# A change to a kernel

A Trainium2 kernel in raw Bass. Each change is traced through the code before it is run; then its result is given, and at the end why.

## The inputs

From the reference program:

~~~python
D_MODEL = 1024
BATCH = 1
SEQ = 1024
DEPTH = 1
CHUNK = 64
Q_BLOCK = 128
SB_HEADS = 8
SB_HEAD_DIM = 64
SB_WIDTH = SB_HEADS * SB_HEAD_DIM
CA_HEADS = 8
CA_HEAD_DIM = 64
CA_WIDTH = CA_HEADS * CA_HEAD_DIM
CA_LEFT_CHUNKS = 8
CA_BAND = (CA_LEFT_CHUNKS + 1) * CHUNK
CA_PAD = CA_LEFT_CHUNKS * CHUNK
REL_CLIP = 128
N_REL = 2 * REL_CLIP + 1
IN_COLS = 3 * SB_WIDTH + 3 * CA_WIDTH + 2 * D_MODEL
PEER_HEADS = 8
PEER_N_KEYS = 128
PEER_N_EXPERTS = PEER_N_KEYS * PEER_N_KEYS
PEER_QUERY_DIM = 256
PEER_HALF = PEER_QUERY_DIM // 2
PEER_TOPK = 16
PEER_TOKEN_BLOCK = 128
RMS_EPS = 1e-6
NEG_INF = -1e30
kernel_name = "hybrid_stickbreak_chunkattn_peer"
_drawn_inputs = setup_inputs
def setup_inputs(seed: int = 0) -> dict:
    key = jax.random.key(seed)
    ks = jax.random.split(key, 16)
    f32 = jnp.float32
    nrm = lambda k, shape, s: jax.random.normal(k, shape, f32) * s
    return {
        "x": nrm(ks[0], (BATCH, SEQ, D_MODEL), 1.0),
        "norm_mix": 1.0 + nrm(ks[1], (DEPTH, D_MODEL), 0.02),
        "w_in": nrm(ks[2], (DEPTH, D_MODEL, IN_COLS), D_MODEL ** -0.5),
        "w_sb_proj": nrm(ks[3], (DEPTH, SB_WIDTH, D_MODEL), SB_WIDTH ** -0.5),
        "w_ca_proj": nrm(ks[4], (DEPTH, CA_WIDTH, D_MODEL), CA_WIDTH ** -0.5),
        "ca_rel_bias": nrm(ks[5], (DEPTH, CA_HEADS, N_REL), 0.5),
        "w_out": nrm(ks[6], (DEPTH, D_MODEL, D_MODEL), D_MODEL ** -0.5),
        "norm_ffn": 1.0 + nrm(ks[7], (DEPTH, D_MODEL), 0.02),
        "peer_w_query": nrm(ks[8], (DEPTH, D_MODEL, PEER_HEADS * PEER_QUERY_DIM), D_MODEL ** -0.5),
        "peer_sub_keys": nrm(ks[9], (DEPTH, PEER_HEADS, 2, PEER_N_KEYS, PEER_HALF), PEER_HALF ** -0.5),
        "peer_u": nrm(ks[10], (DEPTH, PEER_N_EXPERTS, D_MODEL), D_MODEL ** -0.5),
        "peer_v": nrm(ks[11], (DEPTH, PEER_N_EXPERTS, D_MODEL), 0.5),
        "norm_final": 1.0 + nrm(ks[12], (D_MODEL,), 0.02),
    }
def setup_inputs(seed=0):
    import zlib
    import numpy as np
    out = dict(_drawn_inputs(seed))
    spreads = {}
    factors = {}
    for name, (base, spread) in spreads.items():
        noise = np.random.default_rng([zlib.crc32(name.encode()), seed]).standard_normal(out[name].shape)
        drawn = base * np.exp(spread * noise) if base else spread * noise
        out[name] = __import__('jax').numpy.asarray(drawn.astype(out[name].dtype))
    for name, factor in factors.items():
        out[name] = (out[name] * factor).astype(out[name].dtype)
    return out
~~~

## The kernel

This version passes the check below. Parts that the changes do not touch are left out, as marked.

~~~python
from contextlib import ExitStack
import concourse.bass as bass
from concourse import mybir
ALU = mybir.AluOpType
ACT = mybir.ActivationFunctionType
F32 = mybir.dt.float32
I32 = mybir.dt.int32
U32 = mybir.dt.uint32
AX_X = mybir.AxisListType.X
P = 128
D = 1024
S = 1024
NB = S // P
NC = D // P
HD = 64
HEADS = 8
WIDTH = HEADS * HD
NCT = WIDTH // P
HALF = 512
# ... lines 20 to 22 left out
LOWEST = -3.0e38
# ... lines 24 to 27 left out
PH = 8
NK = 128
NS = 2 * PH
TOPK = 16
NEXP = NK * NK
EXP_AND_LN = 6
NSEL = PH * TOPK
def normalise_and_project(nc, x, norm_mix, w_in, rel_reversed, ident, hT, qkT_dram, v_dram, ext_dram, bias_dram):
    XR = 4
    NW = 3
    with ExitStack() as ctx:
        def sb(name, shape, dt=F32):
            return ctx.enter_context(nc.sbuf_tensor(name, shape, dt))
        def sem(name):
            return ctx.enter_context(nc.semaphore(name))
# ... lines 43 to 55 left out
        turned = ctx.enter_context(nc.psum_tensor("turned", [P, 2, NC, P], F32))
        acc = ctx.enter_context(nc.psum_tensor("proj_acc", [P, 4, HALF], F32))
# ... lines 58 to 155 left out
        def _(pe):
            def turn(i):
                for j in range(XR):
                    pe.wait_ge(x_scaled, XR * i + j + 1)
                    pe.wait_ge(h_set, XR * i + j - 1 if j >= 2 or not isinstance(i, int) else 0)
                    for c in range(NC):
                        mm = nc.tensor.transpose(turned[:, j % 2, c, :], xs[:, j, c * P:(c + 1) * P], ident[:, :])
# ... lines 163 to 166 left out
            for a in range(2):
                for n in range(NW):
                    for u in range(UNITS):
# ... lines 170 to 174 left out
                        for c in range(NC):
# ... lines 176 to 181 left out
                            mm = nc.tensor.matmul(acc[:, u % 4, :], lhs, rhs, start=(c == 0), stop=(c == NC - 1))
                        mm.then_inc(acc_full, 1)
def stick_breaking(nc, qkT_dram, v_dram, neg_suffix, neg_ones, ident, masked, oT_dram):
    LARGE = 30.0
    SLOTS = 6
    AHEAD = 4
    STEPS = [(t, j, max(0, j - 4 * t) * P) for t in range(2) for j in range(4 * t + 3, -1, -1)]
    NSTEP = 2 * len(STEPS)
    step = [(h, *STEPS[i]) for i in range(len(STEPS)) for h in range(2)]
    LAST = [n for n, (h, t, j, c0) in enumerate(step) if j == 0]
    with ExitStack() as ctx:
        def sb(name, shape, dt=F32):
            return ctx.enter_context(nc.sbuf_tensor(name, shape, dt))
        def sem(name):
            return ctx.enter_context(nc.semaphore(name))
# ... lines 197 to 209 left out
        wts_set, wts_used, o_set, o_copied = sem("sb_wts"), sem("sb_wts_used"), sem("sb_o"), sem("sb_copied")
# ... lines 211 to 215 left out
        def _(sp):
            def turn(i):
                for h in range(2):
                    sp.wait_ge(wts_used, NSTEP * i)
                    row = i * P + h * HD
# ... lines 221 to 227 left out
        def _(pool):
            nc.gpsimd.memset(zeros[:, :], 0.0).then_inc(zeros_set, 1)
            pool.wait_ge(zeros_set, 1)
            def turn(i):
                for n, (h, t, j, c0) in enumerate(step):
                    first = j == 4 * t + 3
# ... lines 234 to 257 left out
        def _(pe):
            def scores(i, n):
# ... lines 260 to 264 left out
                mm = nc.tensor.matmul(z[:, n % SLOTS, c0:], qk[:, h, 1, j * P:(j + 1) * P],
                                      qk[:, h, 0, t * HALF + c0:(t + 1) * HALF], start=True, stop=True)
                if diag:
                    mm = nc.tensor.matmul(z[:, n % SLOTS, c0:c0 + P], ident[:, :], masked[:, :], start=False, stop=True,
                                          skip_group_check=True)
                mm.then_inc(z_set, 1)
            def after(i, n):
                h, t, j, c0 = step[n]
                pe.wait_ge(soft_set, NSTEP * i + n + 1)
                mm = nc.tensor.matmul(z[:, n % SLOTS, c0:], neg_suffix[:, :], soft[:, n % SLOTS, c0:],
                                      start=False, stop=True, skip_group_check=True)
                if j < 4 * t + 3:
                    old = max(0, j + 1 - 4 * t) * P
                    pe.wait_ge(total_set, TOTALS * i + adds_before(n - 1))
                    mm = nc.tensor.matmul(z[:, n % SLOTS, old:], neg_ones[:, :], total[:, h, old:],
                                          start=False, stop=True, skip_group_check=True)
                mm.then_inc(after_set, 1)
            def values(i, n):
# ... lines 283 to 286 left out
                mm = nc.tensor.matmul(o[:, h, c0:], v[:, h, j, :], wts[:, n % SLOTS, c0:],
# ... lines 288 to 304 left out
        def _(act):
            def log_part(i, n):
                h, t, j, c0 = step[n]
                act.wait_ge(low_set, NSTEP * i + n + 1)
                s = low[:, n % SLOTS, c0:]
                nc.scalar.activation(s, s, ACT.Exp).then_inc(exp_set, 1)
                act.wait_ge(exp_set, NSTEP * i + n + 1)
                nc.scalar.activation(s, s, ACT.Ln, bias=1.0).then_inc(log_set, 1)
            def weights(i, n):
                h, t, j, c0 = step[n]
# ... lines 315 to 317 left out
                nc.scalar.activation(wts[:, n % SLOTS, c0:], z[:, n % SLOTS, c0:], ACT.Exp).then_inc(wts_set, 1)
# ... lines 319 to 330 left out
        def _(dve):
            def limit(i, n):
                h, t, j, c0 = step[n]
                dve.wait_ge(z_set, NSTEP * i + n + 1)
                nc.vector.tensor_single_scalar(low[:, n % SLOTS, c0:], z[:, n % SLOTS, c0:], LARGE, ALU.min).then_inc(low_set, 1)
            def softplus(i, n):
                h, t, j, c0 = step[n]
# ... lines 338 to 341 left out
            def copy_out(i, k):
                n = LAST[k]
                h, t, j, c0 = step[n]
# ... lines 345 to 364 left out
def chunk_attention(nc, qkT_dram, v_dram, ident, bias_dram, oT_dram):
    SLOTS = 2
    step = [(h, qb, min(qb, 4) + 1) for qb in range(NB) for h in range(2)]
    NSTEP = len(step)
    PAIRS = HEADS // 2
    with ExitStack() as ctx:
        def sb(name, shape, dt=F32):
            return ctx.enter_context(nc.sbuf_tensor(name, shape, dt))
        def sem(name):
            return ctx.enter_context(nc.semaphore(name))
        qk = sb("ca_qk", [HD, 2, 2, S])
        v = sb("ca_v", [P, 2, NB, HD])
# ... lines 377 to 380 left out
        mass = sb("ca_mass", [P, 4])
# ... lines 382 to 384 left out
        turned = ctx.enter_context(nc.psum_tensor("ca_turned", [P, 2 * HALF], F32))
# ... lines 386 to 393 left out
        def _(sp):
            def turn(i):
                for h in range(2):
                    sp.wait_ge(o_set, NSTEP * i)
                    row = i * P + h * HD
                    for n in range(2):
                        sp.dma_start(qk[:, h, n, :], qkT_dram[1, n, bass.ds(row, HD), :]).then_inc(head_in[h], 16)
                    sp.dma_start(v[:, h, :, :], v_dram[1, :, bass.ds(row, HD)].rearrange("(b p) d -> p b d", p=P)).then_inc(head_in[h], 16)
# ... lines 402 to 407 left out
        def _(pool):
# ... lines 409 to 412 left out
            def turn(i):
                for n in range(NSTEP):
                    h, qb, nk = step[n]
                    pool.wait_ge(inv_set, NSTEP * i + n + 1)
                    row = prob[:, n % 4, 0:nk * P]
                    nc.gpsimd.tensor_tensor(row, row, inv[:, n % 4:n % 4 + 1].to_broadcast([P, nk * P]), ALU.mult).then_inc(prob_set, 1)
# ... lines 419 to 428 left out
        def _(pe):
            def scores(i, n):
                h, qb, nk = step[n]
# ... lines 432 to 435 left out
                for a in range(0, w, HALF):
                    b = min(w, a + HALF)
                    mm = nc.tensor.matmul(s[:, n % SLOTS, a:b], qk[:, h, 0, qb * P:(qb + 1) * P], qk[:, h, 1, k0 + a:k0 + b],
                                          start=True, stop=True)
                mm.then_inc(s_set, 1)
            def transpose_probs(i, n):
                h, qb, nk = step[n]
                pe.wait_ge(prob_set, NSTEP * i + n + 1)
                pe.wait_ge(probT_set, NSTEP * i + n)
                for b in range(nk):
                    mm = nc.tensor.transpose(turned[:, b * P:(b + 1) * P], prob[:, n % 4, b * P:(b + 1) * P], ident[:, :])
                mm.then_inc(turned_set, 1)
            def values(i, n):
                h, qb, nk = step[n]
# ... lines 450 to 452 left out
                for b in range(nk):
                    mm = nc.tensor.matmul(o[:, h, (qb % 4) * P:(qb % 4 + 1) * P], v[:, h, qb - nk + 1 + b, :], probT[:, n % 2, b, :],
                                          start=(b == 0), stop=(b == nk - 1))
                mm.then_inc(o_set, 1)
            def turn(i):
                for n in range(NSTEP + 3):
                    if n < NSTEP:
                        scores(i, n)
# ... lines 461 to 468 left out
        def _(act):
            def turn(i):
                for n in range(NSTEP + 1):
                    if n < NSTEP:
                        h, qb, nk = step[n]
                        act.wait_ge(neg_set, NSTEP * i + n + 1)
                        nc.scalar.activation(prob[:, n % 4, 0:nk * P], prob[:, n % 4, 0:nk * P], ACT.Exp, bias=neg_top[:, n % 4:n % 4 + 1],
                                             accum_out=mass[:, n % 4:n % 4 + 1]).then_inc(exp_set, 1)
                    if n >= 1:
                        m = n - 1
                        h, qb, nk = step[m]
# ... lines 480 to 487 left out
        def _(dve):
            def biased(i, n):
                h, qb, nk = step[n]
# ... lines 491 to 494 left out
                row = prob[:, n % 4, 0:nk * P]
                nc.vector.tensor_tensor(row, s[:, n % SLOTS, 0:nk * P], bias[:, h, BAND - nk * P:], ALU.add).then_inc(biased_set, 1)
                dve.wait_ge(biased_set, NSTEP * i + n + 1)
                nc.vector.tensor_reduce(neg_top[:, n % 4:n % 4 + 1], row, AX_X, ALU.max, negate=True).then_inc(neg_set, 1)
            def scaled(i, n):
                h, qb, nk = step[n]
                dve.wait_ge(exp_set, NSTEP * i + n + 1)
                nc.vector.reciprocal(inv[:, n % 4:n % 4 + 1], mass[:, n % 4:n % 4 + 1]).then_inc(inv_set, 1)
# ... lines 503 to 521 left out
def gate_and_merge(nc, w_in, w_sb_proj, w_ca_proj, hT, oT_dram, mT_dram):
    GATES = 6 * WIDTH
    with ExitStack() as ctx:
        def sb(name, shape, dt=F32):
            return ctx.enter_context(nc.sbuf_tensor(name, shape, dt))
        def sem(name):
            return ctx.enter_context(nc.semaphore(name))
        oT = sb("oT", [P, 2, NCT, S])
        wg = sb("w_gate", [P, 2, 2, NC, P])
        wp = sb("w_branch", [P, 2, 2, NCT, P])
        gate = sb("gate", [P, 2, 2, HALF])
        part = sb("part", [P, 2, 2, HALF])
        merged = sb("merged", [P, 2, HALF])
        acc = ctx.enter_context(nc.psum_tensor("merge_acc", [P, 2, 4, HALF], F32))
# ... lines 536 to 538 left out
        gate_set, part_set, merged_set = sem("gate_set"), sem("part_set"), sem("merged_set")
        stored = [sem("merge_stored0"), sem("merge_stored1")]
        PAIRS = NC // 2
# ... lines 542 to 546 left out
        def _(sp):
            def turn(i):
                for j in range(2):
                    if not isinstance(i, int):
# ... lines 551 to 560 left out
        def _(pool):
# ... lines 562 to 571 left out
            for u in range(2):
                pool.wait_ge(stored[u], 16 * NC)
        @block.tensor
        def _(pe):
            def turn(i):
                for j in range(2):
                    pe.wait_ge(w_loaded[j], 64 * i + 64)
                    for u in range(2):
                        cols = slice(u * HALF, (u + 1) * HALF)
                        n = 2 * j + u
                        pe.wait_ge(merged_set, 4 * i + n - 1 if n >= 2 else 4 * i)
                        for a in range(2):
                            for c in range(NC):
                                mm = nc.tensor.matmul(acc[:, u, a, :], wg[:, j, a, c, :], hT[:, c, cols], start=(c == 0), stop=(c == NC - 1))
                        mm.then_inc(gates_full, 1)
                        pe.wait_ge(o_in, 32)
                        for a in range(2):
                            for c in range(NCT):
                                mm = nc.tensor.matmul(acc[:, u, 2 + a, :], wp[:, j, a, c, :], oT[:, a, c, cols], start=(c == 0), stop=(c == NCT - 1))
                        mm.then_inc(branches_full, 1)
# ... lines 592 to 595 left out
        def _(act):
            def turn(i):
                for n in range(4):
# ... lines 599 to 601 left out
                    nc.scalar.activation(gate[:, u, :, :], acc[:, u, 0:2, :], ACT.Sigmoid).then_inc(gate_set, 1)
# ... lines 603 to 606 left out
        def _(dve):
            def turn(i):
                for n in range(4):
                    u = n % 2
                    dve.wait_ge(gate_set, 4 * i + n + 1)
                    dve.wait_ge(branches_full, 4 * i + n + 1)
                    dve.wait_ge(merged_set, 4 * i + n - 1 if n >= 2 else 4 * i)
                    nc.vector.tensor_tensor(part[:, u, :, :], gate[:, u, :, :], acc[:, u, 2:4, :], ALU.mult).then_inc(part_set, 1)
                    dve.wait_ge(part_set, 4 * i + n + 1)
                    dve.wait_ge(stored[u], 16 * (2 * i + n // 2))
                    nc.vector.tensor_tensor(merged[:, u, :], part[:, u, 0, :], part[:, u, 1, :], ALU.add).then_inc(merged_set, 1)
            turn(0)
            with dve.Fori(1, PAIRS) as i:
                turn(i)
def route_and_retrieve(nc, x, w_out, norm_ffn, w_query, keysT, expert_u, expert_v, norm_final, ident, mT_dram, out):
# ... lines 622 to 628 stand in the diff
        def sem(name):
            return ctx.enter_context(nc.semaphore(name))
        wo = sb("w_out_sb", [P, NC, D])
        wq = sb("w_query_sb", [P, NC, QG * HALF])
        keys = sb("keys", [P, NS, NK])
        g2 = sb("g2", [P, D])
        gf = sb("gf", [P, D])
        u_rows = sb("u_rows", [P, RU, D])
        v_rows = sb("v_rows", [P, RV, D])
        x1n, x1c = sb("x1_next", [P, D]), sb("x1_now", [P, D])
        h2n, h2c = sb("h2_next", [P, D]), sb("h2_now", [P, D])
        q = sb("query", [P, NS * NK])
        qT = sb("queryT", [P, NS, NK])
# ... lines 642 to 648 stand in the diff
        hot = scores2[:, :, :].rearrange("p a (b i) -> p (a b) i", i=TOPK)
        diag = sb("diag", [P, RV, P])
        tv = sb("top_values", [P, NS, TOPK])
        ti = sb("top_index", [P, NS, TOPK], U32)
        bv = sb("best_values", [P, PH, TOPK])
        bp = sb("best_pos", [P, PH, TOPK], U32)
        bij = sb("best_ij", [P, 2, NSEL], U32)
        eij = sb("expert_ij", [P, 2, NSEL])
        iota = sb("iota", [P, TOPK])
        shifted = sb("shifted", [P, PH, TOPK])
        mass = sb("gate_mass", [P, PH])
        minv = sb("gate_inv", [P, PH])
        gate_n, gate_c = sb("gate_next", [P, NSEL]), sb("gate_now", [P, NSEL])
        idx_n, idx_c = sb("index_next", [P, NSEL], I32), sb("index_now", [P, NSEL], I32)
        dots = sb("dots", [P, NSEL])
        gel = sb("gelu", [P, NSEL])
        wts = sb("expert_wts", [P, NSEL])
        eps = sb("eps2", [P, 1])
        ss, root, rstd = sb("ss2", [P, 1]), sb("root2", [P, 1]), sb("rstd2", [P, 1])
        ssy, rooty, rstdy = sb("ssy", [P, 1]), sb("rooty", [P, 1]), sb("rstdy", [P, 1])
        front = ctx.enter_context(nc.psum_tensor("front", [P, 4, HALF], F32))
        sums = ctx.enter_context(nc.psum_tensor("sums", [P, 2, HALF], F32))
        wo_in = [sem("wo_in0"), sem("wo_in1")]
        g2_in, keys_in, gf_in, eps_set, iota_set = sem("g2_in"), sem("keys_in"), sem("gf_in"), sem("eps2_set"), sem("iota_set")
        m_in, x_in = sem("m_in"), sem("xb_in")
        wq_in = [sem(f"wq_in{i}") for i in range(QG)]
        unit_full, unit_taken = sem("unit_full"), sem("unit_taken")
# ... lines 676 to 682 stand in the diff
        v_free, y_set, ysq_set, yroot_set, yrstd_set, yout_set = (sem("v_free"), sem("y_set"), sem("ysq_set"), sem("yroot_set"),
                                                                  sem("yrstd_set"), sem("yout_set"))
        y_stored, search_passed, pool_passed = sem("y_stored"), sem("search_passed"), sem("pool_passed")
        x_rows = x.rearrange("a (b p) d -> (a b) p d", p=P)
        out_rows = out.rearrange("a (b p) d -> (a b) p d", p=P)
        wq_rows = w_query[0].rearrange("(c p) n -> p c n", p=P)
        def unit(u, b):
            bank = front[:, u % 4, :]
            if u < 2:
                if u == 0:
                    nc.tensor.wait_ge(m_in, 16 * b + 16)
                nc.tensor.wait_ge(unit_taken, 14 * b)
                nc.tensor.wait_ge(wo_in[u], 16)
                for c in range(NC):
                    mm = nc.tensor.matmul(bank, mblk[:, c, :], wo[:, c, u * HALF:(u + 1) * HALF], start=(c == 0), stop=(c == NC - 1))
            elif u < 4:
                nc.tensor.wait_ge(h2_set, b + 1)
# ... lines 700 to 739 stand in the diff
        def search_x1(b, u):
            nc.vector.wait_ge(unit_full, 16 * b + u + 1)
            nc.vector.wait_ge(x_in, 16 * b + 16)
            cols = slice(u * HALF, (u + 1) * HALF)
            nc.vector.tensor_tensor(x1n[:, cols], front[:, u, :], x1n[:, cols], ALU.add).then_inc(x1_set, 1)
        def search_h2(b):
            nc.vector.wait_ge(root_set, b + 1)
# ... lines 747 to 835 stand in the diff
            if s in (UNIT_AT[0] + 2, UNIT_AT[1] + 2):
# ... lines 837 to 866 stand in the diff
                if a == 0:
                    search_block(0)
            sp.dma_start(g2[:, :], norm_ffn.to_broadcast([P, D])).then_inc(g2_in, 16)
            for g in range(QG):
                sp.dma_start(wq[:, :, g * HALF:(g + 1) * HALF], wq_rows[:, :, g * HALF:(g + 1) * HALF]).then_inc(wq_in[g], 16)
            sp.dma_start(keys[:, :, :], keysT).then_inc(keys_in, 16)
            sp.dma_start(gf[:, :], norm_final.rearrange("(a d) -> a d", a=1).to_broadcast([P, D])).then_inc(gf_in, 16)
            with sp.Fori(1, NB) as b:
                search_block(b)
        @block.gpsimd
        def _(pool):
            nc.gpsimd.iota(iota[:, :], [[1, TOPK]], base=0, channel_multiplier=0,
                           allow_small_or_imprecise_dtypes=True).then_inc(iota_set, 1)
            def gather_u(index, col, n, b):
                if b is not None:
                    pool.wait_ge(dot_set, SLOTS * b + n - RU + 1)
                    pool.sem_inc(pool_passed, 1)
                elif n >= RU:
                    pool.wait_ge(dot_set, n - RU + 1)
                pool.indirect_dma_start(u_rows[:, n % RU, :], None, expert_u[0], bass.IndirectOffsetOnAxis(index[:, col:col + 1], 0)).then_inc(u_in[n % RU], 16)
            def gather_v(n, b):
                pool.wait_ge(v_free, SLOTS * b + n + 1)
# ... lines 889 to 908 stand in the diff
            for n in range(TOPK):
                gather_u(idx_n, n, n, None)
            retrieve(0, False)
            with pool.Fori(1, NB - 1) as b:
                retrieve(b, False)
            retrieve(NB - 1, True)
        @block.tensor
        def _(pe):
            pe.sem_inc(v_free, RV)
            for u in range(16):
                unit(u, 0)
            def retrieve(b, last):
                for s in range(SLOTS):
# ... lines 922 to 924 left out
                    pe.wait_ge(v_in[s % RV], 16 * (SLOTS // RV) * b + 16 * (s // RV + 1))
                    for a in range(2):
                        mm = nc.tensor.matmul(sums[:, a, :], diag[:, s % RV, :], v_rows[:, s % RV, a * HALF:(a + 1) * HALF],
                                              start=(s == 0), stop=(s == SLOTS - 1))
                    mm.then_inc(v_free, 1)
                    if not last and unit_at(s) is not None:
                        unit(unit_at(s), b + 1)
            retrieve(0, False)
            with pe.Fori(1, NB - 1) as b:
                retrieve(b, False)
            retrieve(NB - 1, True)
# ... lines 936 to 950 stand in the diff
                act.wait_ge(yout_set, b + 1)
                act.dma_start(out_rows[bass.ds(b, 1)][0] if not isinstance(b, int) else out_rows[b], x1c[:, :]).then_inc(y_stored, 16)
            def retrieve(b, last):
                for s in range(SLOTS):
                    if s % TOPK == 0:
                        act.wait_ge(wts_set, PH * b + s // TOPK + 1)
                    act.wait_ge(v_free, SLOTS * b + s + 1)
# ... lines 958 to 966 stand in the diff
                retrieve(b, False)
            retrieve(NB - 1, True)
            act.wait_ge(y_stored, 16 * NB)
        @block.vector
        def _(dve):
# ... lines 972 to 979 stand in the diff
                nc.vector.tensor_tensor_reduce(row, row, h2, 1.0, 0.0, ALU.mult, ALU.add,
                                               dots[:, n % SLOTS:n % SLOTS + 1]).then_inc(dot_set, 1)
            def weigh(h, gate, b):
                dve.wait_ge(gel_set, PH * b + h + 1)
                hs = slice((h % PH) * TOPK, (h % PH) * TOPK + TOPK)
                if h:
                    dve.wait_ge(diag_set, SLOTS * b + TOPK * (h - PH + 1) if h >= PH else SLOTS * b)
                nc.vector.tensor_tensor(wts[:, hs], gel[:, hs], gate[:, hs], ALU.mult).then_inc(wts_set, 1)
# ... lines 988 to 997 stand in the diff
                    n = s + TOPK
                    if n < SLOTS:
# ... lines 1000 to 1014 stand in the diff
                nc.vector.reciprocal(rstdy[:, :], rooty[:, :]).then_inc(yrstd_set, 1)
# ... lines 1016 to 1023 stand in the diff
            with dve.Fori(1, NB - 1) as b:
                retrieve(b, False)
            retrieve(NB - 1, True)
def constants(nc, ident, neg_suffix, neg_ones, masked):
    with ExitStack() as ctx:
        filled = ctx.enter_context(nc.semaphore("filled"))
        block = ctx.enter_context(nc.Block())
        @block.gpsimd
        def _(pool):
            nc.gpsimd.memset(ident[:, :], 0.0).then_inc(filled, 1)
# ... lines 1034 to 1037 left out
            nc.gpsimd.affine_select(out=ident[:, :], in_=ident[:, :], compare_op=ALU.not_equal, fill=1.0,
# ... lines 1039 to 1043 left out
def program(nc, x, norm_mix, w_in, w_sb_proj, w_ca_proj, rel_reversed, w_out, norm_ffn, w_query, keysT,
# ... lines 1045 to 1053 left out
    with ExitStack() as ctx:
        ident, neg_suffix, neg_ones, masked = (ctx.enter_context(nc.sbuf_tensor(n, [P, P], F32))
                                               for n in ("ident", "neg_suffix", "neg_ones", "masked"))
        constants(nc, ident, neg_suffix, neg_ones, masked)
        with nc.sbuf_tensor("hT", [P, NC, S], F32) as hT:
            normalise_and_project(nc, x, norm_mix, w_in, rel_reversed, ident, hT, qkT_dram, v_dram, ext_dram, bias_dram)
            stick_breaking(nc, qkT_dram, v_dram, neg_suffix, neg_ones, ident, masked, oT_dram)
            chunk_attention(nc, qkT_dram, v_dram, ident, bias_dram, oT_dram)
            gate_and_merge(nc, w_in, w_sb_proj, w_ca_proj, hT, oT_dram, mT_dram)
        route_and_retrieve(nc, x, w_out, norm_ffn, w_query, keysT, expert_u, expert_v, norm_final, ident, mT_dram, out)
_INS = ["x", "norm_mix", "w_in", "w_sb_proj", "w_ca_proj", "ca_rel_bias", "w_out", "norm_ffn", "peer_w_query",
        "peer_sub_keys", "peer_u", "peer_v", "norm_final"]
def kernel(**inputs):
# ... lines 1067 to 1071 left out
    for name in _INS:
# ... lines 1073 to 1075 left out
        if name == "peer_sub_keys":
            a = a[0].transpose(3, 0, 1, 2).reshape(P, NS, NK)
# ... lines 1078 to 1083 left out
~~~

## The check

Each version is built for the chip and then run in the instruction-level simulator with its race detector on. The run must end, and the outputs must be finite and agree with the reference within bounds. A version can fail by a data race, a semaphore race, a deadlock, NaN or inf, wrong values, a read of memory that it has not written, or a refusal by the build. The simulator fills memory that was never written with NaN and refuses most reads of bytes that still belong to an earlier tile.

## Change 1, to the kernel above

~~~diff
--- before.py
+++ after.py
@@ -622,7 +622,10 @@
     RU = 4
     RV = 4
     SLOTS = NSEL
-    QG = PH * 2 * NK // HALF
+    QG = NS * NK // HALF
+    GH = PH // QG
+    GL = NS // QG
+    GE = GH * TOPK
     with ExitStack() as ctx:
         def sb(name, shape, dt=F32):
             return ctx.enter_context(nc.sbuf_tensor(name, shape, dt))
@@ -642,7 +645,7 @@
         scores = sb("scores", [P, NS, NK])
         scores2 = sb("scores2", [P, NS, NK])
         mblk = q[:, 0:D].rearrange("p (c t) -> p c t", t=P)
-        h2T = qT[:, 0:NC, :]
+        h2T = scores2[:, NS - NC:, :]
         junk = scores2[:, 0:NC, :].rearrange("p a n -> p (a n)")
         cand = q[:, :].rearrange("p (h n) -> p h n", h=PH)
         cand2 = qT[:, :, :].rearrange("p (h a) n -> p h (a n)", a=2)
@@ -676,7 +679,7 @@
         x1_set, sq_set, root_set, rstd_set, h2_set = sem("x1_set"), sem("sq2_set"), sem("root2_set"), sem("rstd2_set"), sem("h2_set")
         search = sem("search")
         shift_set, gexp_set, gate_set = sem("shift_set"), sem("gexp_set"), sem("gate_n_set")
-        idx_set, idx_moved, now_set = sem("idx_set"), sem("idx_moved"), sem("now_set")
+        idx_set, idx_moved, gate_moved, now_set = sem("idx_set"), sem("idx_moved"), sem("gate_moved"), sem("now_set")
         u_in = [sem(f"u_in{i}") for i in range(RU)]
         v_in = [sem(f"v_in{i}") for i in range(RV)]
         dot_set, gel_set, wts_set, diag_set = sem("dot_set"), sem("gel_set"), sem("expert_wts_set"), sem("diag_set")
@@ -700,40 +703,38 @@
                 for c in range(4):
                     k = 4 * (u - 2) + c
                     mm = nc.tensor.transpose(bank[:, c * P:(c + 1) * P], h2n[:, k * P:(k + 1) * P], ident[:, :])
-            elif u < 8:
-                nc.tensor.wait_ge(unit_taken, 14 * b + 2)
-                g = u - 4
+            elif (u - 4) % 3 == 0:
+                nc.tensor.wait_ge(unit_taken, 14 * b + max(2, u - 5))
+                g = (u - 4) // 3
                 nc.tensor.wait_ge(wq_in[g], 16)
                 for c in range(NC):
                     mm = nc.tensor.matmul(bank, h2T[:, c, :], wq[:, c, g * HALF:(g + 1) * HALF], start=(c == 0), stop=(c == NC - 1))
-            elif u < 12:
-                nc.tensor.wait_ge(unit_taken, 14 * b + 2 + (u - 8) + 1)
-                for c in range(4):
-                    k = 4 * (u - 8) + c
-                    mm = nc.tensor.transpose(bank[:, c * P:(c + 1) * P], q[:, k * P:(k + 1) * P], ident[:, :])
             else:
-                nc.tensor.wait_ge(unit_taken, 14 * b + 6 + (u - 12) + 1)
-                nc.tensor.wait_ge(keys_in, 16)
-                for c in range(4):
-                    k = 4 * (u - 12) + c
-                    mm = nc.tensor.matmul(bank[:, c * P:(c + 1) * P], qT[:, k, :], keys[:, k, :], start=True, stop=True)
+                nc.tensor.wait_ge(unit_taken, 14 * b + u - 2)
+                for c in range(GL):
+                    k = GL * ((u - 4) // 3) + c
+                    if (u - 4) % 3 == 1:
+                        mm = nc.tensor.transpose(bank[:, c * P:(c + 1) * P], q[:, k * P:(k + 1) * P], ident[:, :])
+                    else:
+                        nc.tensor.wait_ge(keys_in, 16)
+                        mm = nc.tensor.matmul(bank[:, c * P:(c + 1) * P], qT[:, k, :], keys[:, k, :], start=True, stop=True)
             mm.then_inc(unit_full, 1)
         def take(u, b):
             nc.scalar.wait_ge(unit_full, 16 * b + u + 1)
-            if u < 8:
-                nc.scalar.wait_ge(idx_set, b)
+            nc.scalar.wait_ge(idx_set, QG * b)
+            g = (u - 4) // 3
             if u < 4:
                 dst = h2T[:, 4 * (u - 2):4 * (u - 1), :]
-            elif u < 8:
-                dst = q[:, (u - 4) * HALF:(u - 3) * HALF]
-            elif u < 12:
-                dst = qT[:, 4 * (u - 8):4 * (u - 7), :]
+            elif (u - 4) % 3 == 0:
+                dst = q[:, g * HALF:(g + 1) * HALF]
+            elif (u - 4) % 3 == 1:
+                dst = qT[:, GL * g:GL * (g + 1), :]
             else:
-                dst = scores[:, 4 * (u - 12):4 * (u - 11), :]
+                dst = scores[:, GL * g:GL * (g + 1), :]
             nc.scalar.activation(dst, front[:, u % 4, :], ACT.Copy).then_inc(unit_taken, 1)
         def search_norm_act(b):
             nc.scalar.wait_ge(x1_set, 2 * b + 2)
-            nc.scalar.wait_ge(idx_set, b)
+            nc.scalar.wait_ge(idx_set, QG * b - 2 if not isinstance(b, int) or b else 0)
             nc.scalar.activation(junk, x1n[:, :], ACT.Square, accum_out=ss[:, :]).then_inc(sq_set, 1)
             nc.scalar.wait_ge(sq_set, b + 1)
             nc.scalar.activation(root[:, :], ss[:, :], ACT.Sqrt, scale=1.0 / D, bias=eps[:, 0:1]).then_inc(root_set, 1)
@@ -747,89 +748,91 @@
             nc.vector.reciprocal(rstd[:, :], root[:, :]).then_inc(rstd_set, 1)
             nc.vector.wait_ge(rstd_set, b + 1)
             nc.vector.scalar_tensor_tensor(h2n[:, :], x1n[:, :], rstd[:, 0:1], g2[:, :], op0=ALU.mult, op1=ALU.mult).then_inc(h2_set, 1)
-        LISTS, SUMS, PICK = 5 * NS, 5 * NS + 1, 5 * NS + 1 + 5 * PH
+        LISTS, SUMS, PICK = 5 * GL, 5 * GL + 1, 5 * GL + 1 + 5 * GH
         NSEARCH = PICK + 10
-        def after_step(b, n):
-            nc.vector.wait_ge(search, NSEARCH * b + n)
-            nc.vector.sem_inc(search_passed, 1)
-        def search_lists(b, r):
-            rnd = r // 4
-            if r == 0:
-                nc.vector.wait_ge(unit_taken, 14 * b + 14)
-            if r % 4 == 0:
-                after_step(b, rnd * NS)
-            for l in range(4 * (r % 4), 4 * (r % 4) + 4):
-                if rnd == 0:
-                    step = nc.vector.max(tv[:, l, 0:8], scores[:, l, :])
-                elif rnd == 1:
-                    step = nc.vector.max_index(ti[:, l, 0:8], tv[:, l, 0:8], scores[:, l, :])
-                elif rnd == 2:
-                    step = nc.vector.match_replace(scores2[:, l, :], tv[:, l, 0:8], scores[:, l, :], LOWEST)
-                elif rnd == 3:
-                    step = nc.vector.max(tv[:, l, 8:16], scores2[:, l, :])
+        PIECES = 20
+        def search_piece(b, g, piece):
+            def after_step(n):
+                nc.vector.wait_ge(search, QG * NSEARCH * b + NSEARCH * g + n)
+                nc.vector.sem_inc(search_passed, 1)
+            lists, heads, experts = slice(GL * g, GL * g + GL), slice(GH * g, GH * g + GH), slice(GE * g, GE * g + GE)
+            if piece < 5:
+                if piece == 0:
+                    nc.vector.wait_ge(unit_taken, 14 * b + 5 + 3 * g)
+                if piece == 2 and GL * g + GL > NS - NC:
+                    nc.vector.wait_ge(unit_full, 16 * b + 14)
+                if piece or g or not isinstance(b, int) or b:
+                    after_step(piece * GL)
+                for l in range(GL * g, GL * g + GL):
+                    if piece == 0:
+                        step = nc.vector.max(tv[:, l, 0:8], scores[:, l, :])
+                    elif piece == 1:
+                        step = nc.vector.max_index(ti[:, l, 0:8], tv[:, l, 0:8], scores[:, l, :])
+                    elif piece == 2:
+                        step = nc.vector.match_replace(scores2[:, l, :], tv[:, l, 0:8], scores[:, l, :], LOWEST)
+                    elif piece == 3:
+                        step = nc.vector.max(tv[:, l, 8:16], scores2[:, l, :])
+                    else:
+                        step = nc.vector.max_index(ti[:, l, 8:16], tv[:, l, 8:16], scores2[:, l, :])
+                    step.then_inc(search, 1)
+            elif piece == 5:
+                after_step(LISTS)
+                first = tv[:, lists, :][:, 0::2, :].unsqueeze(3).to_broadcast([P, GH, TOPK, TOPK])
+                second = tv[:, lists, :][:, 1::2, :].unsqueeze(2).to_broadcast([P, GH, TOPK, TOPK])
+                nc.vector.tensor_tensor(cand[:, heads, :].rearrange("p h (i j) -> p h i j", j=TOPK), first, second, ALU.add).then_inc(search, 1)
+            elif piece < 11:
+                rnd = piece - 6
+                after_step(SUMS + rnd * GH)
+                for h in range(GH * g, GH * g + GH):
+                    if rnd == 0:
+                        step = nc.vector.max(bv[:, h, 0:8], cand[:, h, :])
+                    elif rnd == 1:
+                        step = nc.vector.max_index(bp[:, h, 0:8], bv[:, h, 0:8], cand[:, h, :])
+                    elif rnd == 2:
+                        step = nc.vector.match_replace(cand2[:, h, :], bv[:, h, 0:8], cand[:, h, :], LOWEST)
+                    elif rnd == 3:
+                        step = nc.vector.max(bv[:, h, 8:16], cand2[:, h, :])
+                    else:
+                        step = nc.vector.max_index(bp[:, h, 8:16], bv[:, h, 8:16], cand2[:, h, :])
+                    step.then_inc(search, 1)
+            elif piece == 11:
+                after_step(PICK)
+                flat = bp[:, heads, :].rearrange("p h k -> p (h k)")
+                nc.vector.tensor_single_scalar(bij[:, 0, experts], flat, 4, ALU.logical_shift_right).then_inc(search, 1)
+                nc.vector.tensor_single_scalar(bij[:, 1, experts], flat, TOPK - 1, ALU.bitwise_and).then_inc(search, 1)
+                nc.vector.tensor_tensor(shifted[:, heads, :], bv[:, heads, :], bv[:, heads, 0:1].to_broadcast([P, GH, TOPK]), ALU.subtract).then_inc(shift_set, 1)
+            elif piece < 18:
+                side, part = (piece - 12) // 3, (piece - 12) % 3
+                after_step(PICK + 2 + piece - 12)
+                rows = hot[:, experts, :]
+                if part == 0:
+                    pos = bij[:, side, experts].unsqueeze(2).to_broadcast([P, GE, TOPK])
+                    nc.vector.tensor_tensor(rows, pos, iota[:, :].unsqueeze(1).to_broadcast([P, GE, TOPK]), ALU.is_equal).then_inc(search, 1)
+                elif part == 1:
+                    rows4 = rows.rearrange("p (h k) i -> p h k i", h=GH)
+                    key = ti[:, lists, :][:, side::2, :].unsqueeze(2).to_broadcast([P, GH, TOPK, TOPK])
+                    nc.vector.tensor_tensor(rows4, rows4, key, ALU.mult).then_inc(search, 1)
                 else:
-                    step = nc.vector.max_index(ti[:, l, 8:16], tv[:, l, 8:16], scores2[:, l, :])
-                step.then_inc(search, 1)
-        def search_sums(b):
-            after_step(b, LISTS)
-            first = tv[:, 0::2, :].unsqueeze(3).to_broadcast([P, PH, TOPK, TOPK])
-            second = tv[:, 1::2, :].unsqueeze(2).to_broadcast([P, PH, TOPK, TOPK])
-            nc.vector.tensor_tensor(cand.rearrange("p h (i j) -> p h i j", j=TOPK), first, second, ALU.add).then_inc(search, 1)
-        def search_best(b, r):
-            rnd = r // 2
-            if r % 2 == 0:
-                after_step(b, SUMS + rnd * PH)
-            for h in range(4 * (r % 2), 4 * (r % 2) + 4):
-                if rnd == 0:
-                    step = nc.vector.max(bv[:, h, 0:8], cand[:, h, :])
-                elif rnd == 1:
-                    step = nc.vector.max_index(bp[:, h, 0:8], bv[:, h, 0:8], cand[:, h, :])
-                elif rnd == 2:
-                    step = nc.vector.match_replace(cand2[:, h, :], bv[:, h, 0:8], cand[:, h, :], LOWEST)
-                elif rnd == 3:
-                    step = nc.vector.max(bv[:, h, 8:16], cand2[:, h, :])
-                else:
-                    step = nc.vector.max_index(bp[:, h, 8:16], bv[:, h, 8:16], cand2[:, h, :])
-                step.then_inc(search, 1)
-        def search_pick(b, r):
-            flat = bp[:, :, :].rearrange("p h k -> p (h k)")
-            if r == 0:
-                after_step(b, PICK)
-                nc.vector.tensor_single_scalar(bij[:, 0, :], flat, 4, ALU.logical_shift_right).then_inc(search, 1)
-                nc.vector.tensor_single_scalar(bij[:, 1, :], flat, TOPK - 1, ALU.bitwise_and).then_inc(search, 1)
-                after_step(b, PICK + 2)
-                nc.vector.tensor_tensor(shifted[:, :, :], bv[:, :, :], bv[:, :, 0:1].to_broadcast([P, PH, TOPK]), ALU.subtract).then_inc(shift_set, 1)
-            elif r < 7:
-                side, part = (r - 1) // 3, (r - 1) % 3
-                after_step(b, PICK + 2 + r - 1)
-                if part == 0:
-                    pos = bij[:, side, :].unsqueeze(2).to_broadcast([P, NSEL, TOPK])
-                    row = iota[:, :].unsqueeze(1).to_broadcast([P, NSEL, TOPK])
-                    nc.vector.tensor_tensor(hot, pos, row, ALU.is_equal).then_inc(search, 1)
-                elif part == 1:
-                    hot4 = hot.rearrange("p (h k) i -> p h k i", h=PH)
-                    key = ti[:, side::2, :].unsqueeze(2).to_broadcast([P, PH, TOPK, TOPK])
-                    nc.vector.tensor_tensor(hot4, hot4, key, ALU.mult).then_inc(search, 1)
-                else:
-                    nc.vector.tensor_reduce(eij[:, side, :], hot, AX_X, ALU.add).then_inc(search, 1)
-            elif r == 7:
-                after_step(b, PICK + 8)
-                nc.vector.wait_ge(idx_moved, b)
-                nc.vector.scalar_tensor_tensor(idx_n[:, :], eij[:, 0, :], float(NK), eij[:, 1, :], op0=ALU.mult, op1=ALU.add).then_inc(idx_set, 1)
-                nc.vector.wait_ge(gexp_set, b + 1)
-                nc.vector.tensor_reduce(mass[:, :], shifted[:, :, :], AX_X, ALU.add).then_inc(search, 1)
-                after_step(b, PICK + 9)
-                nc.vector.reciprocal(minv[:, :], mass[:, :]).then_inc(search, 1)
+                    nc.vector.tensor_reduce(eij[:, side, experts], rows, AX_X, ALU.add).then_inc(search, 1)
+            elif piece == 18:
+                after_step(PICK + 8)
+                nc.vector.wait_ge(idx_moved, QG * (b - 1) + g + 1 if not isinstance(b, int) or b else 0)
+                nc.vector.scalar_tensor_tensor(idx_n[:, experts], eij[:, 0, experts], float(NK), eij[:, 1, experts],
+                                               op0=ALU.mult, op1=ALU.add).then_inc(idx_set, 1)
+                nc.vector.wait_ge(gexp_set, QG * b + g + 1)
+                nc.vector.tensor_reduce(mass[:, heads], shifted[:, heads, :], AX_X, ALU.add).then_inc(search, 1)
+                after_step(PICK + 9)
+                nc.vector.reciprocal(minv[:, heads], mass[:, heads]).then_inc(search, 1)
             else:
-                after_step(b, PICK + 10)
-                nc.vector.tensor_tensor(gate_n[:, :].rearrange("p (h k) -> p h k", h=PH), shifted[:, :, :],
-                                        minv[:, :].unsqueeze(2).to_broadcast([P, PH, TOPK]), ALU.mult).then_inc(gate_set, 1)
-        def search_exp(b):
-            nc.scalar.wait_ge(shift_set, b + 1)
-            nc.scalar.activation(shifted[:, :, :], shifted[:, :, :], ACT.Exp).then_inc(gexp_set, 1)
-        UNIT_AT = [4, 12, 20, 22, 24, 32, 40, 48, 54, 56, 58, 60, 62, 64, 66, 68]
-        LISTS_AT, SUMS_AT = 71, 91
-        BEST_AT, PICK_AT = 92, 102
+                after_step(PICK + 10)
+                nc.vector.tensor_tensor(gate_n[:, experts].rearrange("p (h k) -> p h k", h=GH), shifted[:, heads, :],
+                                        minv[:, heads].unsqueeze(2).to_broadcast([P, GH, TOPK]), ALU.mult).then_inc(gate_set, 1)
+        def search_exp(b, g):
+            heads = slice(GH * g, GH * g + GH)
+            nc.scalar.wait_ge(shift_set, QG * b + g + 1)
+            nc.scalar.activation(shifted[:, heads, :], shifted[:, heads, :], ACT.Exp).then_inc(gexp_set, 1)
+        UNIT_AT = [4, 12, 20, 22, 24, 30, 32, 36, 42, 44, 48, 54, 56, 60, 66, 68]
+        GROUP_AT = [34, 55, 76, 97]
         def unit_at(s):
             return UNIT_AT.index(s) if s in UNIT_AT else None
         def search_dve(s, b):
@@ -837,30 +840,34 @@
                 search_x1(b, 0 if s < UNIT_AT[1] else 1)
             if s == UNIT_AT[1] + 3:
                 search_h2(b)
-            if LISTS_AT <= s < SUMS_AT:
-                search_lists(b, s - LISTS_AT)
-            if s == SUMS_AT:
-                search_sums(b)
-            if BEST_AT <= s < PICK_AT:
-                search_best(b, s - BEST_AT)
-            if PICK_AT <= s < PICK_AT + 9:
-                search_pick(b, s - PICK_AT)
+            for g in range(QG):
+                if GROUP_AT[g] <= s < GROUP_AT[g] + PIECES:
+                    search_piece(b, g, s - GROUP_AT[g])
         def search_act(s, b):
             if s == UNIT_AT[1] + 2:
                 search_norm_act(b)
-            u = unit_at(s - 2) if s >= 2 else None
+            u = unit_at(s - 1) if s else None
             if u is not None and u >= 2:
                 take(u, b)
-            if s == PICK_AT + 2:
-                search_exp(b)
+            for g in range(QG):
+                if s == GROUP_AT[g] + 14:
+                    search_exp(b, g)
+        def late_dve(s):
+            for k in (2 * s, 2 * s + 1):
+                if k < 2 * PIECES:
+                    search_piece(0, 2 + k // PIECES, k % PIECES)
+        def late_act(s):
+            for g in range(2):
+                if s == (g * PIECES + 12) // 2:
+                    search_exp(0, 2 + g)
         block = ctx.enter_context(nc.Block())
         @block.sync
         def _(sp):
             def search_block(b):
                 sp.wait_ge(unit_full, 16 * b)
-                sp.wait_ge(idx_set, b)
+                sp.wait_ge(idx_set, QG * b - 2 if not isinstance(b, int) else 0)
                 sp.dma_start(mblk, mT_dram.rearrange("(c p) t -> p c t", p=P)[:, :, bass.ds(b * P, P)]).then_inc(m_in, 16)
-                sp.wait_ge(now_set, 3 * b)
+                sp.wait_ge(now_set, 2 * b)
                 sp.dma_start(x1n[:, :], x_rows[bass.ds(b, 1)][0]).then_inc(x_in, 16)
             for a in range(2):
                 sp.dma_start(wo[:, :, a * HALF:(a + 1) * HALF], w_out[0].rearrange("(c p) n -> p c n", p=P)[:, :, a * HALF:(a + 1) * HALF]).then_inc(wo_in[a], 16)
@@ -889,20 +896,27 @@
                 pool.sem_inc(pool_passed, 1)
                 pool.indirect_dma_start(v_rows[:, n % RV, :], None, expert_v[0], bass.IndirectOffsetOnAxis(idx_c[:, n:n + 1], 0)).then_inc(v_in[n % RV], 16)
             def retrieve(b, last):
-                for n in range(RU):
-                    pool.wait_ge(u_in[n], 16 * (SLOTS // RU) * b + 16 * (TOPK // RU))
-                for n in range(RV):
-                    pool.wait_ge(v_in[n], 16 * (SLOTS // RV) * b)
-                pool.wait_ge(idx_set, b + 1)
-                pool.sem_inc(pool_passed, 1)
-                nc.gpsimd.tensor_copy(idx_c[:, :], idx_n[:, :]).then_inc(idx_moved, 1)
-                pool.wait_ge(idx_moved, b + 1)
+                def move_indices(g):
+                    if not isinstance(b, int) or b:
+                        for n in range(RU):
+                            pool.wait_ge(u_in[n], 16 * (SLOTS // RU) * (b - 1) + 16 * (GE // RU) * (g + 1))
+                        for n in range(RV):
+                            pool.wait_ge(v_in[n], 16 * (SLOTS // RV) * (b - 1) + 16 * (GE // RV) * (g + 1))
+                    pool.wait_ge(idx_set, QG * b + g + 1)
+                    pool.sem_inc(pool_passed, 1)
+                    experts = slice(GE * g, GE * g + GE)
+                    nc.gpsimd.tensor_copy(idx_c[:, experts], idx_n[:, experts]).then_inc(idx_moved, 1)
+                    pool.wait_ge(idx_moved, QG * b + g + 1)
+                    pool.sem_inc(pool_passed, 1)
                 for s in range(SLOTS):
+                    for g in range(QG):
+                        if s == max(0, GE * g - TOPK):
+                            move_indices(g)
                     if s + TOPK < SLOTS:
                         gather_u(idx_c, s + TOPK, s + TOPK, b)
                     elif not last:
                         if s + TOPK == SLOTS:
-                            pool.wait_ge(idx_set, b + 2)
+                            pool.wait_ge(idx_set, QG * (b + 1) + 1)
                         gather_u(idx_n, s + TOPK - SLOTS, s + TOPK, b)
                     gather_v(s, b)
             pool.wait_ge(idx_set, 1)
@@ -936,15 +950,18 @@
         @block.scalar
         def _(act):
             act.wait_ge(eps_set, 1)
-            for s in range(SLOTS):
-                search_act(s, 0)
+            search_norm_act(0)
+            for u in range(2, 16):
+                take(u, 0)
+                if u == 9:
+                    search_exp(0, 0)
             def gelu(h, b):
                 act.wait_ge(dot_set, SLOTS * b + TOPK * h + TOPK)
                 hs = slice((h % PH) * TOPK, (h % PH) * TOPK + TOPK)
                 nc.scalar.activation(gel[:, hs], dots[:, hs], ACT.Gelu).then_inc(gel_set, 1)
             def finish(b):
                 act.wait_ge(y_set, b + 1)
-                act.wait_ge(idx_set, min(b + 2, NB) if isinstance(b, int) else b + 2)
+                act.wait_ge(idx_set, min(QG * (b + 2), QG * NB) if isinstance(b, int) else QG * (b + 2))
                 nc.scalar.activation(junk, x1c[:, :], ACT.Square, accum_out=ssy[:, :]).then_inc(ysq_set, 1)
                 act.wait_ge(ysq_set, b + 1)
                 nc.scalar.activation(rooty[:, :], ssy[:, :], ACT.Sqrt, scale=1.0 / D, bias=eps[:, 0:1]).then_inc(yroot_set, 1)
@@ -958,9 +975,12 @@
                     nc.scalar.activation(diag[:, s % RV, :], ident[:, :], ACT.Copy, scale=wts[:, s:s + 1]).then_inc(diag_set, 1)
                     if s % TOPK == TOPK - 1 and not (last and s == SLOTS - 1):
                         gelu(s // TOPK + 1, b)
+                    if isinstance(b, int) and b == 0:
+                        late_act(s)
                     if not last:
                         search_act(s, b + 1)
                 finish(b)
+            search_exp(0, 1)
             gelu(0, 0)
             retrieve(0, False)
             with act.Fori(1, NB - 1) as b:
@@ -972,8 +992,11 @@
             nc.vector.memset(eps[:, :], EPS).then_inc(eps_set, 1)
             dve.wait_ge(g2_in, 16)
             dve.wait_ge(iota_set, 1)
-            for s in range(SLOTS):
-                search_dve(s, 0)
+            for u in range(2):
+                search_x1(0, u)
+            search_h2(0)
+            for piece in range(PIECES):
+                search_piece(0, 0, piece)
             def dot(n, h2, b):
                 row = u_rows[:, n % RU, :]
                 dve.wait_ge(u_in[n % RU], 16 * (SLOTS // RU) * b + 16 * (n // RU + 1))
@@ -988,10 +1011,14 @@
             def retrieve(b, last):
                 dve.wait_ge(dot_set, SLOTS * b + TOPK)
                 nc.vector.tensor_copy(h2c[:, :], h2n[:, :]).then_inc(now_set, 1)
-                dve.wait_ge(wts_set, PH * b + 1)
-                nc.vector.tensor_copy(gate_c[:, :], gate_n[:, :]).then_inc(now_set, 1)
-                dve.wait_ge(now_set, 3 * b + 2)
+                dve.wait_ge(now_set, 2 * b + 1)
                 for s in range(SLOTS):
+                    for g in range(QG):
+                        if s == max(0, GE * g - 2):
+                            dve.wait_ge(wts_set, PH * b + 2 * g + 1)
+                            dve.wait_ge(gate_set, QG * b + g + 1)
+                            experts = slice(GE * g, GE * g + GE)
+                            nc.vector.tensor_copy(gate_c[:, experts], gate_n[:, experts]).then_inc(gate_moved, 1)
                     if s == 1:
                         dve.wait_ge(y_stored, 16 * b)
                         nc.vector.tensor_copy(x1c[:, :], x1n[:, :]).then_inc(now_set, 1)
@@ -1000,15 +1027,18 @@
                         dot(n, h2c[:, :], b)
                     elif not last:
                         dot(n, h2n[:, :], b)
+                    if isinstance(b, int) and b == 0:
+                        late_dve(s)
                     if not last:
                         search_dve(s, b + 1)
                     if n % TOPK == TOPK - 1:
                         if n < SLOTS:
+                            dve.wait_ge(gate_moved, QG * b + n // GE + 1)
                             weigh(n // TOPK, gate_c, b)
                         elif not last:
-                            dve.wait_ge(gate_set, b + 2)
+                            dve.wait_ge(gate_set, QG * (b + 1) + 1)
                             weigh(n // TOPK, gate_n, b)
-                dve.wait_ge(now_set, 3 * b + 3)
+                dve.wait_ge(now_set, 2 * b + 2)
                 dve.wait_ge(v_free, SLOTS * b + SLOTS + RV)
                 nc.vector.tensor_tensor(x1c[:, :], sums[:, :, :].rearrange("p a n -> p (a n)"), x1c[:, :], ALU.add).then_inc(y_set, 1)
                 dve.wait_ge(yroot_set, b + 1)
@@ -1016,8 +1046,10 @@
                 dve.wait_ge(yrstd_set, b + 1)
                 dve.wait_ge(gf_in, 16)
                 nc.vector.scalar_tensor_tensor(x1c[:, :], x1c[:, :], rstdy[:, 0:1], gf[:, :], op0=ALU.mult, op1=ALU.mult).then_inc(yout_set, 1)
-            for n in range(TOPK):
-                dot(n, h2n[:, :], 0)
+            for piece in range(PIECES):
+                if piece < TOPK:
+                    dot(piece, h2n[:, :], 0)
+                search_piece(0, 1, piece)
             dve.wait_ge(gate_set, 1)
             weigh(0, gate_n, 0)
             retrieve(0, False)
~~~

### Trace

1. Hunks in order, without judgement.
   - Constants: `QG`, and new `GH`, `GL`, `GE`.
   - `h2T` moves from `qT` to `scores2[:, NS - NC:, :]`.
   - New semaphore `gate_moved`.
   - `unit` and `take` are reordered into projection, transpose and score units per group (banks `u % 4`, `unit_taken`, `idx_set`).
   - `search_norm_act` waits for `QG * b - 2`.
   - The search becomes `search_piece(b, g, piece)` in four groups, over `tv`, `ti`, `bv`, `bp`, `scores2`, `q`, `qT`, `shifted`, `idx_n`, `gate_n`.
   - New `UNIT_AT` and `GROUP_AT`; new `late_dve` and `late_act`.
   - SP: the waits on `idx_set` and `now_set` change.
   - Pool: `move_indices(g)` per group.
   - ACT: a new prologue, `late_act`, and `finish` waits.
   - DVE: a new prologue, grouped `gate_c` copies on `gate_moved`, and new waits before `weigh`.

2. Sizes. NS = 16, NK = 128, HALF = 512, so QG = 16*128/512 = 4. GH = 8/4 = 2, GL = 16/4 = 4, GE = 2*16 = 32. QG was 8*2*128/512 = 4 before, so `wq` and `wq_in` keep their size. LISTS = 20, SUMS = 21, PICK = 31, NSEARCH = 41. Increments of `search` per group are 20 lists, 1 sum, 10 best, 2 for `bij`, 6 for pieces 12 to 17, and 2 in piece 18, which makes 41. Piece 18 waits for 31+8 = 39 and piece 19 for 41. The counts agree.

3. Does moving `h2T` into `scores2` lists 8 to 15 collide with the search? Projection units are 4, 7, 10 and 13. Piece 2 writes lists 4g to 4g+3, and for g = 2 and 3 it runs `nc.vector.wait_ge(unit_full, 16 * b + 14)`, which means unit 13 has finished reading `h2T`. `hot` rows 32g to 32g+31 at 16 elements are flat 512g to 512g+511, the same four lists. `junk` is lists 0 to 7, and its wait `QG * b - 2` covers groups 0 and 1 of the earlier block. The writes of `h2T` in `take` wait for `idx_set` at `QG * b`, after all four groups. This closes.

4. Front banks. Takes start at u = 2, so take u leaves the block count at u-1. Unit 6 waits for 4 and reuses bank 2, emptied at count 1. Unit 7 waits for 2 and reuses bank 3, emptied by take 3 at count 2. Unit 10 waits for 5 and reuses bank 2, emptied by take 6 at count 5. Unit 13 waits for 8 and reuses bank 1, emptied by take 9 at 8. Transpose unit 5 waits for 3, which is take 4, the writer of its `q` columns. Score unit 6 waits for 4, which is take 5. The bank reuse is ordered.

5. Can the prologue stall? Group 0 piece 0 waits for `unit_taken` at 5, take 6. Piece 18 needs `gexp_set` 1, issued by ACT after take 9, and units up to 9 need nothing from DVE beyond `search_h2(0)`. Pool passes `idx_set` 1 and gathers rows 0 to 15; row n waits for `dot_set` n-3. DVE alternates `dot(piece, ...)` with group 1. Piece 11 of group 1 raises `shift_set` to 2 after dot 11, and ACT answers with `search_exp(0, 1)`. Group 1 ends, ACT runs `gelu(0, 0)`, and `weigh(0, gate_n, 0)` sets `wts_set` to 1. The prologue runs through.

6. Late groups in `retrieve(0)`. `late_dve` covers k = 0 to 39, s = 0 to 19. Piece 11 of group 2 is k = 11, s = 5; ACT's exp is at s = 6; piece 18 is k = 18, s = 9. ACT's step 6 needs `v_free` 7, that is three PE steps after the initial 4. Pool step 2 needs dots only up to 15, already done. Group 3 has piece 11 at s = 15, exp at s = 16, piece 18 at s = 19. ACT step 16 needs `wts_set` 2, given by the weigh at DVE step 15. No cycle so far.

7. Pool `move_indices`: s = 0, 16, 48, 80. For b = 0 the waits on `u_in` and `v_in` are skipped, and `idx_set` 1, 2, 3 and 4 are reached by DVE step 19 at the latest. Pool step 16 gathers u row 32 from `idx_c` group 1, which has just been copied and waited for by `pool.wait_ge(idx_moved, QG * b + g + 1)`. This is consistent.

8. The grouped `gate_c` copy on DVE: `if s == max(0, GE * g - 2)` gives s = 0, 30, 62, 94. It begins with `dve.wait_ge(wts_set, PH * b + 2 * g + 1)`. For b = 0 the thresholds are 1, 3, 5, 7. Who raises `wts_set` by then? The only printed producer is `weigh`, one increment per call, on DVE itself. Calls in the loop occur when `n % TOPK == TOPK - 1`, with n = s + 16:
   - before the loop: head 0, count 1;
   - s = 15, n = 31: head 1, count 2;
   - s = 31, n = 47: head 2, count 3;
   - s = 47: head 3, count 4;
   - s = 63: head 4, count 5.

   At s = 0 the wait for 1 holds. At s = 30 the wait for 3 meets a count of 2.

9. Can anything else supply the third increment? The weigh that would do so is `weigh(2, gate_c, 0)` at s = 31 on the same engine, later in its stream. It also sits behind `dve.wait_ge(gate_moved, QG * b + n // GE + 1)`, with n // GE = 47 // 32 = 1, threshold 2, and that count is raised only by the very copy being held at s = 30. ACT only waits on `wts_set` (`act.wait_ge(wts_set, PH * b + s // TOPK + 1)`). The `wts_set` in `stick_breaking` is another semaphore. Is the group index misread? At g = 1 the copied experts are 32 to 63, heads 2 and 3, and head 2 is not yet weighed. The wait cannot be met.

10. What the others do then. DVE has done dots up to n = 45. Pool waits at `dot_set` for row 50 (threshold 47). ACT reaches s = 31, runs `gelu(2)`, which needs `dot_set` 48, and stops. PE runs out of `diag`. All engines wait behind DVE, on every schedule.

11. Does a race or build fault come earlier? SP's second `mblk` load writes `q[:, 0:1024]`, candidate groups 0 and 1, after `idx_set` 2 and `unit_full` 16, so late groups 2 and 3 in `q[:, 1024:]` are untouched. ACT's `junk` write at s = 14 likewise stays in lists 0 to 7. `take` for block 1 starts at s = 21 and waits for `idx_set` 4, reached at DVE step 19. The removed third `now_set` increment goes with `2 * b + 2` and SP's `2 * b`. New operands are slices of operand kinds already used, and memory does not grow. No earlier fault is found in the printed lines.

12. Weighing: the one finding is certain and independent of timing. DVE waits at step 30 of the first block for an increment that only its own step 31 makes. The forecast is a deadlock.

Verdict before the run: it deadlocks (chance of passing: 3 in 100).

### Result

The version deadlocked.

~~~text
DeadlockException: Deadlock detected!
simulate(): machine quiescent with 6 timeline(s) still parked — deadlock:
  Core 0: DVE waits for an instruction of its own.
  The program has branches, so an instruction said to be still to come may never run.
  Core 0: DVE is stuck at I-12806 (EventSemaphore, just before kernel.py:1021): expert_wts_set (Sem205) is 2 and must be >= 3. DVE I-12815 (TensorTensor, kernel.py:1010) would add 1, but comes 7 instructions after this wait, on the same engine; 21 more instructions would add to it.
  Core 0: PL is stuck at I-4808 (EventSemaphore, just before kernel.py:893): dot_set (Sem203) is 46 and must be >= 47. DVE I-14846 (ISA, kernel.py:1003) would add 1, but comes 3 instructions after I-12806, where DVE is stuck; 337 more instructions would add to it.
  Core 0: PE is stuck at I-8966 (EventSemaphore, just before kernel.py:941): diag_set (Sem206) is 32 and must be >= 33. ACT I-11095 (Activation, kernel.py:975) would add 1, but comes 4 instructions after I-11089, where ACT is stuck; 351 more instructions would add to it.
  Core 0: ACT is stuck at I-11089 (Activation, kernel.py:961): dot_set (Sem203) is 46 and must be >= 48. DVE I-14846 (ISA, kernel.py:1003) would add 1, but comes 3 instructions after I-12806, where DVE is stuck; 337 more instructions would add to it.
  Core 0: SP is stuck at I-14742 (FusedRegOps, just before kernel.py:869): unit_full (Sem180) is 22 and must be >= 32. PE I-8977 (Matmult, kernel.py:720) would add 1, but comes 7 instructions after I-8966, where PE is stuck; 25 more instructions would add to it.
~~~

## Trying a fix

Steps 8 and 9 of the trace found this fault. The message's `expert_wts_set` at 2, needed at 3, is the `g == 1` wait before the `gate_c` copy; the increment 7 instructions later is head 2's `weigh`. Counting only completed heads suffices: `2 * g`, or 1 for group 0.

~~~diff
--- before.py
+++ after.py
@@ -1016,5 +1016,5 @@
                     for g in range(QG):
                         if s == max(0, GE * g - 2):
-                            dve.wait_ge(wts_set, PH * b + 2 * g + 1)
+                            dve.wait_ge(wts_set, PH * b + max(1, 2 * g))
                             dve.wait_ge(gate_set, QG * b + g + 1)
                             experts = slice(GE * g, GE * g + GE)
~~~

At s = 0, 30, 62 and 94 the count is already 1, 2, 4 and 6 above `PH * b`, so the wait ends. It still covers the previous block's readers of each `gate_c` slice, whose last count is at most `PH * b`. The `gate_moved` thresholds 1 to 4 follow their copies. The remaining risk is a hidden race in the later blocks' grouped search, or in a left-out line; the printed counts show none. Chance of passing: 79 in 100.

The patched version passed the check.

The run confirms the forecast: the simulator finds no deadlock and no race behind the fault, though the patched version was not run on a chip. The patch cures the fault, since each threshold now counts heads already weighed and still covers the previous block's readers of `gate_c`. It gives up no part of the grouped copy, and the printed lines show no other wait to mend.

## Why change 1 failed

By the code's in-order DVE stream, a wait cannot be met by an increment behind it on its own engine.

The passing kernel was safe because its single wait, before the loop, asked for `PH * b + 1`, which the preceding `weigh` had already issued.

The Trainium skill's page on debugging hangs lists unsatisfiable semaphore waits as a cause, so a chip would hang too (not run).

The trace in hindsight. Steps 8 and 9 decided it, and both hold. Step 10's state of the other engines agrees with the message.

The failing run settles the doubts of steps 5 and 6 as far as they bear on block 0 up to s = 30: the prologue ran through and DVE reached that step. The bank and `scores2` reuse of steps 3 and 4 is settled for the simulator only, by the patched version's pass. The trace named no second fault, and that pass showed none.

To carry over. When a copy is split into groups inside a loop, evaluate each group's wait threshold at its own loop index, and count which increments that engine has already issued there. A wait whose count needs an increment that only the same engine makes, later in its own stream, cannot be met.
